# A change to a kernel

A Trainium2 kernel in raw Bass. Each change is traced through the code before it is run; then its result is given, and at the end why.

## The inputs

From the reference program:

~~~python
D_MODEL = 1024
BATCH = 1
SEQ = 512
DEPTH = 1
GRID_W = 64
CTX_LEN = 256
D_MIX = D_MODEL
D_FOURIER = D_MIX // 2
FOURIER_GROUPS = 4
FOURIER_GD = D_FOURIER // FOURIER_GROUPS
D_RG = D_MIX - D_FOURIER
RG_HEADS = 8
RG_HD = D_RG // RG_HEADS
D_IN = D_FOURIER + 2 * D_RG
CONV_W = 4
CONV_PAD_LO = 2
CONV_PAD_HI = CONV_W - 1 - CONV_PAD_LO
RG_C = 8.0
N_EXPERTS = 32
TOP_K = 4
D_FF = D_MODEL
SWIGLU_LIMIT = 7.0
SWIGLU_ALPHA = 1.702
MOE_BLOCK = 256
N_MOD = 6
EPS = 1e-6
kernel_name = 'hybrid_fourier_rglru_moe_dit'
_drawn_inputs = setup_inputs
def setup_inputs(seed: int = 0) -> dict:
    key = jax.random.key(seed)
    ks = jax.random.split(key, 32)
    def nrm(k, shape, scale):
        return jax.random.normal(k, shape, jnp.float32) * scale
    u = jax.random.uniform(ks[14], (DEPTH, 2, D_RG), jnp.float32, 0.9, 0.999)
    a0 = u ** (1.0 / RG_C)
    rg_lam = jnp.log(a0) - jnp.log1p(-a0)
    return {
        'x': nrm(ks[0], (BATCH, SEQ, D_MODEL), 1.0),
        'c': nrm(ks[1], (BATCH, D_MODEL), 1.0),
        'ctx': nrm(ks[2], (BATCH, CTX_LEN, D_MODEL), 1.0),
        'c_ctx': nrm(ks[3], (D_MODEL,), 1.0),
        'w_mod': nrm(ks[4], (DEPTH, D_MODEL, N_MOD * D_MODEL), 0.5 * D_MODEL ** -0.5),
        'b_mod': nrm(ks[5], (DEPTH, N_MOD * D_MODEL), 0.02),
        'g_norm_mix': 1.0 + nrm(ks[6], (DEPTH, D_MODEL), 0.02),
        'g_norm_ffn': 1.0 + nrm(ks[7], (DEPTH, D_MODEL), 0.02),
        'w_in': nrm(ks[8], (DEPTH, D_MODEL, D_IN), D_MODEL ** -0.5),
        'w_fourier': nrm(ks[9], (DEPTH, FOURIER_GROUPS, FOURIER_GD, FOURIER_GD), FOURIER_GD ** -0.5),
        'conv_w': nrm(ks[10], (DEPTH, CONV_W, D_RG), CONV_W ** -0.5),
        'conv_b': nrm(ks[11], (DEPTH, D_RG), 0.02),
        'rg_w_a': nrm(ks[12], (DEPTH, 2, RG_HEADS, RG_HD, RG_HD), RG_HD ** -0.5),
        'rg_b_a': nrm(ks[13], (DEPTH, 2, D_RG), 0.02),
        'rg_w_x': nrm(ks[15], (DEPTH, 2, RG_HEADS, RG_HD, RG_HD), RG_HD ** -0.5),
        'rg_b_x': nrm(ks[16], (DEPTH, 2, D_RG), 0.02),
        'rg_lam': rg_lam,
        'g_out_fourier': 1.0 + nrm(ks[17], (DEPTH, D_FOURIER), 0.02),
        'g_out_rg': 1.0 + nrm(ks[18], (DEPTH, D_RG), 0.02),
        'w_out': nrm(ks[19], (DEPTH, D_MIX, D_MODEL), D_MIX ** -0.5),
        'w_router': nrm(ks[20], (DEPTH, D_MODEL, N_EXPERTS), D_MODEL ** -0.5),
        'b_router': nrm(ks[21], (DEPTH, N_EXPERTS), 0.01),
        'w_gate_up': nrm(ks[22], (DEPTH, N_EXPERTS, D_MODEL, 2 * D_FF), D_MODEL ** -0.5),
        'b_gate_up': nrm(ks[23], (DEPTH, N_EXPERTS, 2 * D_FF), 0.01),
        'w_down': nrm(ks[24], (DEPTH, N_EXPERTS, D_FF, D_MODEL), D_FF ** -0.5),
        'b_down': nrm(ks[25], (DEPTH, N_EXPERTS, D_MODEL), 0.01),
        'g_final': 1.0 + nrm(ks[26], (D_MODEL,), 0.02),
    }
def setup_inputs(seed=0):
    import zlib
    import numpy as np
    out = dict(_drawn_inputs(seed))
    spreads = {}
    factors = {'g_norm_mix': 5.076,
     'g_norm_ffn': 3.339,
     'rg_b_a': 8.0,
     'rg_b_x': 8.0,
     'g_out_fourier': 6.766,
     'g_out_rg': 7.54,
     'b_router': 21.202,
     'b_gate_up': 22.649,
     'b_down': 64.0,
     'g_final': 7.827}
    for name, (base, spread) in spreads.items():
        noise = np.random.default_rng([zlib.crc32(name.encode()), seed]).standard_normal(out[name].shape)
        drawn = base * np.exp(spread * noise) if base else spread * noise
        out[name] = jnp.asarray(drawn.astype(out[name].dtype))
    for name, factor in factors.items():
        out[name] = (out[name] * factor).astype(out[name].dtype)
    return out
~~~

## The kernel

This version passes the check below. Parts that the changes do not touch are left out, as marked.

~~~python
import numpy as np
import concourse.bass as bass
from concourse import mybir
from contextlib import ExitStack
F32 = mybir.dt.float32
F32R = mybir.dt.float32r
BF16 = mybir.dt.bfloat16
I32 = mybir.dt.int32
U32 = mybir.dt.uint32
ALU = mybir.AluOpType
ACT = mybir.ActivationFunctionType
AX = mybir.AxisListType
P = 128
D = 1024
KD = D // P
NL, NC = 512, 256
TL, TC = NL // P, NC // P
DF = 512
DR = 512
GT = DF // P
RT = DR // P
# ... lines 22 to 25 left out
CH = 512
# ... lines 27 to 29 left out
CG = 2
# ... lines 31 to 42 left out
KB = 1024
COLS = {}
# ... lines 45 to 48 left out
    COLS[_name] = (_at, _at + _n)
    _at += _n
NCOL = _at
# ... lines 52 to 88 left out
def build(nc, x, ctx, w_mod, b_mod, w_in, w_fourier, rg_w_a, rg_w_x, w_out, w_router, b_router,
          wgu, bias_rows, wd, g_norm_ffn, g_final, cols, cst, dft, out):
    h_dram = nc.dram_tensor("h_rows", (NL, D), F32, kind="Internal").ap()
    y_dram = nc.dram_tensor("out_parts", (NL * CG, YW), F32, kind="Internal").ap()
    with ExitStack() as stack:
        base = 16512
        RING = base
        SLOT = [RING + 16 * KB * i for i in range(6)]
        ZA = RING + 96 * KB
        ZB = ZA + 24 * KB
        ZD = ZB + 22 * KB
        ZX = ZD + 32 * KB
        SM = ZX + 16 * KB
        SBUF_END = 229344
        def at(name, shape, off, dt=F32):
            return nc.alloc_sbuf_tensor_at(name, shape, dt, offset=off)
# ... lines 105 to 111 left out
        ps = stack.enter_context(nc.psum_tensor("ps", [P, 8, 512], F32))
        def sem(name):
            return stack.enter_context(nc.semaphore(name))
        wm_first = [at("wm_0", [P, 2, 2 * D], ZD), at("wm_1", [P, 2, 2 * D], ZD + 16 * KB),
                    at("wm_2", [P, 2, 2 * D], SLOT[3]), at("wm_3", [P, 2, 2 * D], SLOT[4])]
        wm_rest = [at("wm_a", [P, KD, CH], ZD), at("wm_b", [P, KD, CH], ZD + 16 * KB)]
        x_in = at("x_in", [P, TL, D], ZX)
        c_in = at("c_in", [P, TC, D], ZB)
        xs_c = at("xs_c", [P, TC, D], ZB + 8 * KB)
        junk = at("junk", [P, D], ZB + 16 * KB)
        wf = at("wf", [P, GT, P], ZB + 20 * KB)
        xs_l = at("xs_l", [P, TL, D], SLOT[5])
        win = [at(f"win_{i}", [P, KD, CH], SLOT[(4, 1, 2)[i]]) for i in range(3)]
        hT_l = at("hT_l", [P, KD, NL], ZA)
        hT_c = at("hT_c", [P, KD, NC], ZA + 16 * KB)
        hT_l_hi = at("hT_l_hi", [P, KD, NL], SLOT[0], F32R)
        hT_l_lo = at("hT_l_lo", [P, KD, NL], ZA, F32R)
        hT_c_hi = at("hT_c_hi", [P, KD, NC], SLOT[5], F32R)
        hT_c_lo = at("hT_c_lo", [P, KD, NC], ZA + 16 * KB, F32R)
        win_hi = [at(f"win_hi_{i}", [P, KD, P], SLOT[3] + 4 * KB * i, F32R) for i in range(4)]
        win_lo = [at(f"win_lo_{i}", [P, KD, CH], SLOT[(4, 1, 2)[i]], F32R) for i in range(3)]
        gnf = at("gnf", [P, D], SLOT[5] + 12 * KB)
        bc = at("bc", [P, 4, D], ZX)
        mod_rows = at("mod_rows", [2, 2 * D], ZB)
        fold = [at("f_even", [P, GT, NL // 2], SLOT[5]), at("f_odd", [P, GT, NL // 2], SLOT[5] + 4 * KB)]
# ... lines 137 to 143 stand in the diff
        cv = at("cv", [P, NX - 3], ZB + 6400)
        NB = NC + NL
        xc = at("xc", [P, RT, NB], ZB + 9600)
        gelu = at("gelu", [P, RT, NL], ZA + 16 * KB)
        Am = at("Am", [P, 2, RT, NB], SLOT[0])
        Um = at("Um", [P, 2, RT, NB], SLOT[1] + 8 * KB)
        Rm = at("Rm", [P, RT, NB], SLOT[3])
# ... lines 151 to 160 stand in the diff
        hT2 = [at(f"hT2_{i}", [P, KD, P], SLOT[5] + 4 * KB * i) for i in range(2)]
        junk2 = at("junk2", [P, D], SLOT[5] + 8 * KB)
        RA = ZX
        lg = at("lg", [P, TL, NE], RA)
        ex = at("ex", [P, TL, NE], RA + 512)
        msk = at("msk", [P, TL, NE], RA + 1536)
# ... lines 167 to 175 left out
        lgT = at("lgT", [NE, NL], RA + 5 * KB)
# ... lines 177 to 184 left out
        ring = at("ring", [P, NR, CK, 2, HF], SLOT[0])
        window = [at(f"window_{i}", [P, CK, 2, HF], w) for i, w in enumerate((ZD, ZD + 8 * KB, ZD + 16 * KB, ZD + 24 * KB))]
        xg = at("xg", [P, D], ZB + 16 * KB)
        bias_raw = at("bias_raw", [P, 3 * CH], ZB + 14 * KB)
        bias_w = at("bias_w", [P, 3 * CH], ZB + 8 * KB, F32R)
        gfin = at("gfin", [P, D], ZX + 8 * KB)
        osb = at("osb", [P, YW], ZB + 20 * KB)
# ... lines 192 to 196 left out
        xT = at("xT", [P, KD, M], ZB + 14 * KB)
        y_sb = at("y_sb", [P, TL, D], SLOT[0])
        o_sb = at("o_sb", [P, TL, D], SLOT[2])
        junk3 = at("junk3", [P, D], SLOT[3])
# ... lines 201 to 203 left out
        pc = small("pc", [P, NCOL])
        MM = at("MM", [P, GT, 2, P], SLOT[5] + 12 * KB)
# ... lines 206 to 211 left out
        rsf = small("rsf", [P, 4, TL])
# ... lines 213 to 238 left out
        def col(name):
            a, b = COLS[name]
            return pc[:, a:b]
        def const(name):
            a, b = CST[name]
            return csb[:, a:b]
        ident, ones = const("ident"), const("ones")
        shift_col = sh[:, :, 0:1]
        ffn_gate = bc[:, 3, 0:YW]
        item_no = const("slot")[:, 0:NI]
        wm_v = w_mod.rearrange("(k p) n -> p k n", p=P)
        win_v = w_in.rearrange("(k p) n -> p k n", p=P)
        wo_v = w_out.rearrange("(k p) n -> p k n", p=P)
        rows = lambda a: a.rearrange("(t p) d -> p t d", p=P)
        names = """ld_cols ld_cst ld_wf ld_ctx ld_x ld_wm0 ld_wm1 ld_wm2 ld_wm3 ld_win0 ld_win1 ld_win2 ld_wbd
            ld_zm0 ld_zm1 ld_bc ld_gnf ld_wo0 ld_wo1 ld_wr ld_bias dve_step act_step
            bias_hi csil_ready mod_done mod_copied mod_turned zeroed t_done t_by_act t_by_dve
# ... lines 256 to 263 stand in the diff
            gate_free lg_turned dve_u slot_used moved_a moved_b meta_done at_done xt_done
            bias_used held g_ready act_ready sel_ready idx_ready cur_ready pick_ready s_sig aT_ready
            xT_ready o_copied gathered scattered ssq_out
            rt_out out_ready stored"""
        S = {n: sem(n) for n in names.split()}
        w_ld = [sem(f"w_loaded_{c}") for c in range(NCH)]
        def load_chunk(sp, c, e, p):
            s = bass.ds((p * NCH + c) & (NR - 1), 1)
            src = wgu[e, c, :, :] if c < NGU else wd[e, c - NGU, :, :]
            sp.dma_start(ring[:, s, :, :, :].rearrange("p s k g n -> p (s k g n)"), src).then_inc(w_ld[c], 16)
# ... lines 274 to 276 left out
        ROW_SUMS = (0, 1, 4, 5, 6, 7)
# ... lines 278 to 283 left out
        def pair(i):
            return ps[:, 2 * i:2 * i + 2, :].rearrange("p b n -> p (b n)")
# ... lines 286 to 292 left out
        def fourier_pair(t):
            return pair((2, 3, 1, 2)[t])
# ... lines 295 to 300 left out
        def _(sp):
            def load(dst, src, name, n=16):
                sp.dma_start(dst, src).then_inc(S[name], 16)
            load(pc[:, :], cols, "ld_cols")
            load(csb[:, :], cst, "ld_cst")
            load(c_in[:, :, :], rows(ctx), "ld_ctx")
            load(x_in[:, :, :], rows(x), "ld_x")
            for i in range(4):
                load(wm_first[i][:, :, :], wm_v[:, 2 * i:2 * i + 2, 0:2 * D], f"ld_wm{i}")
            load(win[1][:, :, :], win_v[:, :, CH:2 * CH], "ld_win1")
            load(wf[:, :, :], w_fourier.rearrange("g i j -> i g j"), "ld_wf")
            sp.wait_ge(S["zeroed"], BC_ZERO)
            load(bc[0:1, :, :].rearrange("p a d -> p (a d)"), b_mod[2 * D:6 * D].partition_broadcast(1), "ld_bc")
            for i in range(8):
# ... lines 315 to 318 left out
                load(wm_rest[i % 2][:, :, :], wm_v[:, :, (4 + i) * CH:(5 + i) * CH], f"ld_zm{i % 2}")
                if i == 1:
                    load(win[2][:, :, :], win_v[:, :, 2 * CH:3 * CH], "ld_win2")
                    sp.wait_ge(S["zeroed"], WBD_ZERO)
                    for a, w in enumerate((rg_w_a, rg_w_x)):
                        v = w.rearrange("d (t s) i j -> s i (d t) j", s=2)
                        for h in range(2):
                            load(wbd[64 * h:64 * h + 64, a, :, 64 * h:64 * h + 64], v[h], "ld_wbd")
                if i == 2:
                    sp.wait_ge(S["mod_done"], 4)
                    load(win[0][:, :, :], win_v[:, :, 0:CH], "ld_win0")
                    load(wr[:, :, :], w_router.rearrange("(k p) e -> p k e", p=P), "ld_wr")
                    load(br[0:NE, 0:1], b_router.rearrange("(e o) -> e o", o=1), "ld_wr")
            sp.wait_ge(S["z_ready"], 7)
            load(wo[0][:, :, :], wo_v[:, 0:4, :], "ld_wo0")
            sp.wait_ge(S["f_done"], GT)
            load(dft_sb[:, 0, :, :], dft[0].rearrange("(m p) n -> p m n", p=P), "ld_wf")
            load(dft_sb[:, 1, :, :], dft[1].rearrange("(m p) n -> p m n", p=P), "ld_wf")
            sp.wait_ge(S["y_done"], 4)
# ... lines 338 to 362 stand in the diff
            sp.wait_ge(S["h_stored"], 16 * TL)
            sp.wait_ge(S["gathered"], 16)
            load_chunk(sp, 8, 0, 0)
            load_chunk(sp, 9, 0, 0)
            sp.wait_ge(S["table_ready"], 1)
# ... lines 368 to 370 left out
            def load_expert(i, ahead, ahead_of_last):
                e = sp.value_load(order_i[0:1, bass.ds(i, 1)], min_val=0, max_val=NE - 1)
                for c in range(NCH):
# ... lines 374 to 380 left out
                    load_chunk(sp, c, e, i)
# ... lines 382 to 386 left out
            load(gfin[:, :], g_final.partition_broadcast(P), "ld_gnf")
# ... lines 388 to 396 left out
        def _(pool):
            nc.gpsimd.memset(wbd[:, :, :, :], 0.0).then_inc(S["zeroed"], 1)
            pool.wait_ge(S["ld_cst"], 16)
            nc.gpsimd.tensor_copy(beforeb[:, :], const("before"))
            nc.gpsimd.tensor_copy(onesb[:, :], ones).then_inc(S["bf_ready"], 1)
            pool.wait_ge(S["xs_ready"], TC + TL)
            nc.gpsimd.memset(bc[:, :, :], 0.0).then_inc(S["zeroed"], 1)
            def win_part(j):
                pool.wait_ge(S["win_hi_ready"], j + 1)
                raw, hi, lo = win_tile(j)
                nc.gpsimd.tensor_tensor(lo, raw, hi[:, :, :].bitcast(F32), ALU.subtract).then_inc(S["win_lo_ready"], 1)
# ... lines 408 to 410 left out
            for i in range(2):
                nc.gpsimd.memset(xp[i][:, 0:PAD_LO], 0.0)
                nc.gpsimd.memset(xp[i][:, PAD_LO + NC:PAD_LO + NC + 3], 0.0)
# ... lines 414 to 418 left out
            for k in range(KD):
                pool.wait_ge(S["hc_t"], k + 1)
                last = nc.gpsimd.tensor_tensor(hT_c_lo[:, k, :], hT_c[:, k, :], hT_c_hi[:, k, :].bitcast(F32), ALU.subtract)
# ... lines 422 to 424 left out
            for n in range(2 * RT):
                d, t = n // RT, n % RT
                pool.wait_ge(S["a_ready"], n + 1)
                if n == 0:
                    pool.wait_ge(S["conv_done"], RT)
                if n >= 2:
                    pool.wait_ge(S["w_ready"], n - 1)
# ... lines 432 to 439 stand in the diff
            pool.wait_ge(S["bias_hi"], 1)
            nc.gpsimd.tensor_tensor(bias_w[P // 2:P, :], bias_raw[P // 2:P, :], bias_w[P // 2:P, :].bitcast(F32),
                                    ALU.subtract).then_inc(S["bias_ready"], 1)
            pool.wait_ge(S["bias_ready"], 1)
            nc.gpsimd.memset(xg[:, :], 0.0).then_inc(S["xg_zero"], 1)
            pool.wait_ge(S["xg_zero"], 1)
            pool.wait_ge(S["h_stored"], 16 * TL)
            last_row = pool.to_reg(NL - 1)
            last_part = pool.to_reg(NL * CG - 1)
# ... lines 449 to 453 left out
            pool.wait_ge(S["x2_ready"], TL)
            pool.dma_start(y_dram.rearrange("(t p j) d -> p t (j d)", p=P, j=CG), xl[:, :, :]).then_inc(S["scattered"], 16)
            pool.wait_ge(S["table_ready"], 1)
            n = pool.value_load(n_items[0:1, 0:1], min_val=NE, max_val=NI)
            def scatter(b):
                pool.wait_ge(S["cur_ready"], b + 1)
                pool.wait_ge(S["o_copied"], b + 1)
# ... lines 461 to 470 left out
                        pool.wait_ge(S["xt_done"], b + 1)
                        pool.nop(nofuse=True)
                        gather()
                    with pool.If(b == n):
                        scatter(b)
# ... lines 476 to 481 stand in the diff
            def norm(t0, t1, src, name):
                act.wait_ge(S[name], 16)
                for t in range(t0, t1):
                    if t:
                        act.wait_ge(S["ssq_in"], t)
                    A(junk[:, :], src[:, t - t0, :], ACT.Square, accum_out=ss[:, t:t + 1]).then_inc(S["ssq_in"], 1)
                act.wait_ge(S["ssq_in"], t1)
                A(ss[:, t0:t1], ss[:, t0:t1], ACT.Sqrt, bias=const("eps"), scale=1.0 / D).then_inc(S["root_in"], 1)
            act.wait_ge(S["ld_cst"], 16)
            norm(0, TC, c_in, "ld_ctx")
            norm(TC, TC + TL, x_in, "ld_x")
            def evac_T(u):
                act.wait_ge(S["t_done"], u + 1)
                A(T_unit(u), ps[:, u % 4, :], ACT.Copy).then_inc(S["t_by_act"], 1)
            for u in range(0, TU, 2):
                evac_T(u)
            def win_part(j):
# ... lines 499 to 504 left out
                raw, hi, lo = win_tile(j)
                A(hi[:, :, :], raw, ACT.Copy).then_inc(S["win_hi_ready"], 1)
# ... lines 507 to 511 left out
            for k in range(KD):
                A(hT_l_hi[:, k, :], hT_l[:, k, :], ACT.Identity, bias=sh[:, k, 0:1], scale=sc[:, k, 0:1]).then_inc(S["hl_by_act"], 1)
            for k in range(KD):
                A(hT_c_hi[:, k, :], hT_c[:, k, :], ACT.Identity, bias=sh[:, k, 1:2], scale=sc[:, k, 1:2]).then_inc(S["hc_hi"], 1)
            act.wait_ge(S["zeroed"], EDGES_ZERO)
            for t in range(RT):
# ... lines 518 to 520 left out
                A(xp[t % 2][:, PAD_LO:PAD_LO + NC], ps[:, t % 2, 0:NC], ACT.Copy)
                A(xp[t % 2][:, NC + 5:NC + 5 + NL], ps[:, 2 + t % 2, :], ACT.Copy).then_inc(S["xr_copied"], 1)
                win_part(4 + t)
            for t in range(RT):
                act.wait_ge(S["gr_done"], t + 1)
                win_part(8 + t)
                A(gelu[:, t, :], ps[:, 4 + t, :], ACT.Gelu_apprx_tanh).then_inc(S["gelu_done"], 1)
            act.wait_ge(S["sp_ready"], 1)
            A(sp_t[:, 2, :], sp_t[:, 1, :], ACT.Exp, scale=-1.0).then_inc(S["sp_ready"], 1)
            for g in range(GT):
                act.wait_ge(S["f_done"], g + 1)
                A(upper[:, g, :], ps[:, 4 + g, NL // 2:], ACT.Copy).then_inc(S["f_upper"], 1)
            for d in range(2):
                for t in range(RT):
                    n = 2 * (RT * d + t)
                    act.wait_ge(S["gate_mm"], n + 1)
                    if d == 1 and t == 0:
                        act.wait_ge(S["root_ready"], RT)
                        act.wait_ge(S["ix_ready"], 2 * RT)
                    A(Rm[:, t, :], pair(n % 2)[:, NC:NC + NB], ACT.Sigmoid,
                      bias=pc[:, COLS["b_a"][0] + RT * d + t:COLS["b_a"][0] + RT * d + t + 1]).then_inc(S["sig_done"], 1)
                    act.wait_ge(S["gate_mm"], n + 2)
                    A(Um[:, d, t, :], pair((n + 1) % 2)[:, NC:NC + NB], ACT.Sigmoid,
                      bias=pc[:, COLS["b_x"][0] + RT * d + t:COLS["b_x"][0] + RT * d + t + 1]).then_inc(S["sig_done"], 1)
                if d == 0:
                    act.wait_ge(S["sp_ready"], 3)
                for t in range(RT):
                    m = RT * d + t
                    act.wait_ge(S["sig_done"], 2 * m + 1)
                    A(Am[:, d, t, :], Rm[:, t, :], ACT.Exp, scale=nsp[:, 0, m:m + 1]).then_inc(S["a_ready"], 1)
                for t in range(RT):
                    m = RT * d + t
                    act.wait_ge(S["a_ready"], m + 1)
                    A(Rm[:, t, :], Rm[:, t, :], ACT.Tanh, scale=nsp[:, 1, m:m + 1]).then_inc(S["th_ready"], 1)
                if d == 1:
# ... lines 556 to 593 stand in the diff
                    act.wait_ge(S["ssq_ffn"], t)
                A(junk2[:, :], xl[:, t, :], ACT.Square, accum_out=ss[:, t:t + 1]).then_inc(S["ssq_ffn"], 1)
            def root_x2(t):
                act.wait_ge(S["ssq_ffn"], t + 1)
                A(rsf[:, 3, t:t + 1], ss[:, t:t + 1], ACT.Sqrt, bias=const("eps"), scale=1.0 / D).then_inc(S["rt_ffn"], 1)
            def copy_hT2(t):
# ... lines 600 to 602 left out
                A(hT2[t % 2][:, :, :].rearrange("p k n -> p (k n)"), pair(2 + t % 2), ACT.Copy).then_inc(S["ht_copied"], 1)
# ... lines 604 to 608 left out
            A(sh[:, :, 0], ps[:, 1, 256:256 + KD], ACT.Copy)
# ... lines 610 to 615 left out
            for t in range(TL):
                last = A(ex[:, t, :], lg[:, t, :], ACT.Exp, bias=rs8[:, t:t + 1])
            last.then_inc(S["ex_ready"], 1)
            for c in range(NW):
                act.wait_ge(w_ld[c], 16)
                A(window[c][:, :, :, :], ring_chunk(c, 0), ACT.Copy).then_inc(S["moved_a"], 1)
            def copy_aT(h, b):
                act.wait_ge(S["at_done"], 2 * b + 1 + h)
                A(aT[:, h, :, :].rearrange("p i n -> p (i n)"), ps[:, 3, h * GW:(h + 1) * GW], ACT.Copy).then_inc(S["aT_ready"], 1)
            def sigmoid(h, b):
                act.wait_ge(S["g_ready"], 2 * b + 1 + h)
                A(sg[:, :], gb[:, :], ACT.Sigmoid, scale=ALPHA).then_inc(S["s_sig"], 1)
            def move(c, p, b):
# ... lines 629 to 631 left out
                A(window[c % NW][:, :, :, :], ring_chunk(c, p), ACT.Copy).then_inc(S["moved_b"], 1)
            act.wait_ge(S["table_ready"], 1)
            n = act.value_load(n_items[0:1, 0:1], min_val=NE, max_val=NI)
            with act.Fori(0, NI) as b:
                with act.If(b < n):
                    p = act.value_load(item_p[0:1, bass.ds(b, 1)], min_val=0, max_val=NE - 1)
                    A(table_kept[:, :], ones[:, 0:1], ACT.Sigmoid)
# ... lines 639 to 646 left out
            def square_out(t):
# ... lines 648 to 650 left out
                A(junk3[:, :], y_sb[:, t, :], ACT.Square, accum_out=ss[:, t:t + 1]).then_inc(S["ssq_out"], 1)
            def root_out(t):
                act.wait_ge(S["ssq_out"], t + 1)
                A(rsf[:, 1, t:t + 1], ss[:, t:t + 1], ACT.Sqrt, bias=const("eps"), scale=1.0 / D).then_inc(S["rt_out"], 1)
# ... lines 655 to 658 left out
        def _(dve):
            V = nc.vector
            steps = [0]
            def link(ins):
                steps[0] += 1
                ins.then_inc(S["dve_step"], 1)
                dve.wait_ge(S["dve_step"], steps[0])
# ... lines 666 to 671 left out
            V.tensor_tensor(sp_t[:, 1, :], sp_t[:, 0, :], col("lam"), ALU.max).then_inc(S["sp_ready"], 1)
# ... lines 673 to 685 left out
            for q in range(4):
                V.tensor_copy(mod_rows[:, q * CH:(q + 1) * CH], ps[32 * q:32 * q + 2, 6, :]).then_inc(S["mod_copied"], 1)
# ... lines 688 to 697 left out
            for k in range(KD):
# ... lines 699 to 701 left out
                V.tensor_tensor(hT_l_lo[:, k, :], hT_l[:, k, :], hT_l_hi[:, k, :].bitcast(F32), ALU.subtract).then_inc(S["hl_by_dve"], 1)
# ... lines 703 to 732 left out
            dve.wait_ge(S["sp_ready"], 2)
# ... lines 734 to 745 left out
            V.tensor_scalar(nsp[:, 1, :], q_, RG_C, None, ALU.mult).then_inc(S["sp_ready"], 1)
# ... lines 747 to 767 left out
            def ix(d):
                for t in range(RT):
                    dve.wait_ge(S["sig_done"], 2 * (RT * d + t) + 2)
                    V.tensor_tensor(Um[:, d, t, :], Um[:, d, t, :], xc[:, t, :], ALU.mult).then_inc(S["ix_ready"], 1)
            def weigh(d):
                for t in range(RT):
                    m = RT * d + t
                    dve.wait_ge(S["q_ready"], m + 1)
                    dve.wait_ge(S["th_ready"], m + 1)
                    V.scalar_tensor_tensor(Rm[:, t, :], Qm[m % 2][:, :], 1.0, Rm[:, t, :], ALU.add, ALU.mult).then_inc(S["w_ready"], 1)
            def drive(d):
                for t in range(RT):
                    m = RT * d + t
                    dve.wait_ge(S["root_ready"], m + 1)
                    V.tensor_tensor(Um[:, d, t, :], Um[:, d, t, :], Rm[:, t, :], ALU.mult).then_inc(S["ix_ready"], 1)
            def scan(d):
                for t in range(RT):
                    a, u = Am[:, d, t, :], Um[:, d, t, :]
                    if t == 0:
                        dve.wait_ge(S["ix_ready"], 2 * RT * (d + 1))
                        if d == 1:
                            dve.wait_ge(S["a_ready"], 2 * RT)
                    if d == 0:
                        link(V.tensor_tensor_scan(u[:, 0:NC], a[:, 0:NC], u[:, 0:NC], 0.0, ALU.mult, ALU.add))
                        link(V.tensor_tensor_scan(u[:, NC:], a[:, NC:], u[:, NC:], u[:, NC - 1:NC], ALU.mult, ALU.add))
                    else:
                        link(V.tensor_tensor_scan(u[:, 0:NC][:, ::-1], a[:, 0:NC][:, ::-1], u[:, 0:NC][:, ::-1], 0.0, ALU.mult, ALU.add))
                        link(V.tensor_tensor_scan(u[:, NC:][:, ::-1], a[:, NC:][:, ::-1], u[:, NC:][:, ::-1], u[:, 0:1], ALU.mult, ALU.add))
            f_fold(0, 3)
            f_fold(3, 4)
            ix(0)
            for i in range(4):
                y_copy(i)
            weigh(0)
            drive(0)
# ... lines 803 to 829 stand in the diff
            dve.wait_ge(S["ld_x"], 32)
# ... lines 831 to 839 stand in the diff
                dve.wait_ge(S["pr_read"], t + 1)
                V.tensor_tensor(xl[:, t, :], xl[:, t, :], Fb[:, t, :], ALU.add).then_inc(S["x2_ready"], 1)
            def ffn_norm(t):
                dve.wait_ge(S["rt_ffn"], t + 1)
                link(V.reciprocal(rsf[:, 3, t:t + 1], rsf[:, 3, t:t + 1]))
                V.scalar_tensor_tensor(h_sb[:, t, :], xl[:, t, :], rsf[:, 3, t:t + 1], bc[:, 2, :], ALU.mult, ALU.mult).then_inc(S["h_ready"], 1)
# ... lines 846 to 850 left out
            dve.wait_ge(S["rsf_ready"], 2)
# ... lines 852 to 862 left out
            V.tensor_copy(bc[M:P, 3, 0:YW], bc[M:P, 3, YW:D])
            def pick_slots(b, e):
                return V.scalar_tensor_tensor(sel[:, :, :], const("slot").unsqueeze(1).to_broadcast([P, TL, P]),
# ... lines 866 to 872 left out
            def pick_expert(b):
                V.tensor_scalar(pick[:, :].rearrange("p (j m) -> p j m", j=CG), const("expert_of_row").unsqueeze(2).to_broadcast([P, CG, M]),
# ... lines 875 to 880 left out
            def hold_numbers(v):
                V.scalar_tensor_tensor(idx_h[:, :], idx_n[:, :], float(CG), const("part"), ALU.mult, ALU.add)
# ... lines 883 to 950 left out
            V.memset(osb[:, :], 0.0).then_inc(S["o_copied"], 1)
# ... lines 952 to 967 left out
            V.tensor_scalar(table[:, 3 * NI + NE:3 * NI + 2 * NE], const("expert")[0:NE, :], place[:, 3:4], blocks[:, 0:1], ALU.is_gt, ALU.mult).then_inc(S["ended_ready"], 1)
# ... lines 969 to 1005 left out
            with dve.Fori(0, NI) as b:
                with dve.If(b < n):
# ... lines 1008 to 1011 left out
                        dve.wait_ge(S["slot_used"], NCH * b + c - NW + 1)
                        move(c, p)
                    def first_of_next(c):
                        dve.wait_ge(S["slot_used"], NCH * b + NCH + c - NW + 1)
                        move(c, p_next)
# ... lines 1017 to 1022 stand in the diff
                    swiglu(0, b)
                    second(8)
                    second(9)
                    swiglu(1, b)
                    dve.wait_ge(S["scattered"], 16 * b + 32)
                    V.tensor_copy(idx_c[:, :], idx_h[:, :]).then_inc(S["cur_ready"], 1)
                    dve.wait_ge(S["bias_used"], b + 1)
# ... lines 1030 to 1035 left out
                    V.scalar_tensor_tensor(osb[:, :], ps[:, 2, :], gate_h[:, 0:1], ffn_gate, ALU.mult, ALU.mult).then_inc(S["o_copied"], 1)
                    first_of_next(3)
            dve.wait_ge(S["ld_gnf"], 32)
            def scaled(t):
                dve.wait_ge(S["rt_out"], t + 1)
                link(V.reciprocal(rsf[:, 1, t:t + 1], rsf[:, 1, t:t + 1]))
                V.scalar_tensor_tensor(o_sb[:, t, :], y_sb[:, t, :], rsf[:, 1, t:t + 1], gfin[:, :], ALU.mult, ALU.mult).then_inc(S["out_ready"], 1)
# ... lines 1043 to 1045 left out
        def _(pe):
            MMUL = nc.tensor.matmul
# ... lines 1048 to 1082 left out
            def project(j, bank, h_hi, h_lo, n, waits=False):
                raw, hi, lo = win_tile(j)
# ... lines 1085 to 1092 left out
            def latents(j, bank, waits=False):
                return project(j, bank, hT_l_hi, hT_l_lo, NL, waits)
# ... lines 1095 to 1107 left out
            for g in range(GT):
                pe.wait_ge(S["gelu_done"], g + 1)
                latents(8 + g, 4 + g).then_inc(S["f_done"], 1)
            def gates(d):
                for t in range(RT):
                    for a in range(2):
# ... lines 1114 to 1118 left out
                        if n >= 2:
                            pe.wait_ge(S["sig_done"], n - 1)
                        if n == 2 * RT:
                            pe.wait_ge(S["y_copied"], 4)
                        v = pair(n % 2)
                        MMUL(v[:, NC:2 * NC], wbd[:, a, RT * d + t, :], xc[:, t, 0:NC], start=True, stop=True)
                        MMUL(v[:, 2 * NC:], wbd[:, a, RT * d + t, :], xc[:, t, NC:], start=True, stop=True).then_inc(S["gate_mm"], 1)
            def z_sum(j, i):
                if j >= 2:
                    pe.wait_ge(S["bc_ready"], j - 1)
                pe.wait_ge(S["z_ready"], i + 1)
                MMUL(ps[:, 2 + i % 2, :], ones, bc[:, i // 2, (i % 2) * CH:(i % 2 + 1) * CH], start=True, stop=True).then_inc(S["z_done"], 1)
            gates(0)
            pe.wait_ge(S["f_copied"], 2)
            pe.wait_ge(S["sig_done"], 2 * RT)
            for s in range(2):
                for m in range(TL // 2):
                    for g in range(GT):
                        last = MMUL(ps[:, 4 + 2 * s + m, g * P:(g + 1) * P], fold[s][:, g, m * P:(m + 1) * P], MM[:, g, s, :],
                                    start=True, stop=True)
                        if s and m == 0:
                            last = MMUL(ps[0:1, 2, g * P:(g + 1) * P], upper[:, g, 0:1], MM[:, g, 0, :], start=True, stop=True)
                    last.then_inc(S["y_done"], 1)
            pe.wait_ge(S["y_copied"], 4)
            pe.wait_ge(S["ld_wf"], 48)
            for g in range(GT):
                for s in range(2):
                    for m in range(TL // 2):
                        last = MMUL(ps[:, 4 + g, :], Y[:, s, m, g * P:(g + 1) * P], dft_sb[:, s, m, :],
                                    start=(m == 0 and s == 0), stop=(m == 1 and s == 1))
# ... lines 1149 to 1158 stand in the diff
                    for g in range(GT):
                        last = MMUL(ps[:, 0, TL * i + t:TL * i + t + 1], sq(g, t), ones[:, 0:1], start=(g == 0), stop=(g == GT - 1))
# ... lines 1161 to 1188 stand in the diff
            project_fourier(2)
            pe.wait_ge(S["pf_copied"], 1)
# ... lines 1191 to 1197 stand in the diff
                if t >= 3:
                    pe.wait_ge(S["pr_read"], t - 2)
                project_recurrent(t)
            def turn_h(t):
                pe.wait_ge(S["h_ready"], t + 1)
                if t < 2:
# ... lines 1204 to 1206 left out
                for k in range(KD):
                    last = nc.tensor.transpose(pair(2 + t % 2)[:, k * P:(k + 1) * P], h_sb[:, t, k * P:(k + 1) * P], ident)
                    if k % 4 == 3:
                        last.then_inc(S["ht_done"], 1)
            def route(t):
                pe.wait_ge(S["ht_copied"], t + 1)
                for k in range(KD):
                    last = MMUL(ps[0:NE, lg_bank(t), t * P:(t + 1) * P], wr[:, k, :], hT2[t % 2][:, k, :], start=(k == 0), stop=(k == KD - 1))
                last.then_inc(S["lg_done"], 1)
            def shift_columns():
                pe.wait_ge(S["z_ready"], 4)
                for k in range(KD):
                    MMUL(ps[:, 1, 256 + k:257 + k], bc[:, 1, k * P:(k + 1) * P], ones[:, 0:1], start=True, stop=True)
            def route_shift():
                for k in range(KD):
                    MMUL(ps[0:NE, 0, 3 * P:3 * P + 1], wr[:, k, :], shift_col[:, k, :], start=(k == 0), stop=(k == KD - 1))
# ... lines 1223 to 1260 left out
            MMUL(ps[0:NE, 6, 0:NE], ones[0:NE, 0:NE], later[:, :], start=True, stop=True).then_inc(S["place_turned"], 1)
            pe.wait_ge(S["blocks_ready"], 1)
            MMUL(ps[0:NE, 4, 0:1], later[:, :], blocks[:, :], start=True, stop=True).then_inc(S["begin_done"], 1)
# ... lines 1264 to 1270 left out
            MMUL(ps[:, 5, 0:3 * NI + 2 * NE + 1], ones[0:NE, :], table[:, :], start=True, stop=True).then_inc(S["items_done"], 1)
# ... lines 1272 to 1274 left out
            def bias(bank):
                return MMUL(ps[:, bank, :], pick[:, :], bias_w[:, bank * CH:(bank + 1) * CH], start=True, stop=False)
            def gate_up(h, k0, k1, b):
                for k in range(k0, k1):
# ... lines 1279 to 1281 left out
                    for j in range(CG):
                        last = MMUL(ps[M * j:M * (j + 1), h, :].rearrange("m (g n) -> m g n", g=2), xT[:, k, :],
# ... lines 1284 to 1286 left out
            def down(h, k0, k1, b):
                for k in range(k0, k1):
# ... lines 1289 to 1292 left out
                    for y in range(CG):
                        last = MMUL(ps[M * y:M * (y + 1), 2, :], aT[:, h, i, M * j:M * (j + 1)],
# ... lines 1295 to 1305 left out
            n = pe.value_load(n_items[0:1, 0:1], min_val=NE, max_val=NI)
            with pe.Fori(0, NI) as b:
                with pe.If(b < n):
                    pe.wait_ge(S["gate_free"], b + 1)
                    slots_meta(b + 2)
# ... lines 1311 to 1321 stand in the diff
                    down(0, 0, 4, b)
                    act_to_channels(1, b)
                    rows_to_channels(16 * b + 32)
                    pe.wait_ge(S["aT_ready"], 2 * b + 2)
                    down(1, 0, 4, b)
_PERM = serpentine_order()
def expert_biases(b_gate_up, b_down):
    gu = np.asarray(b_gate_up)[0].reshape(NE, 2, 2, CG, GW).transpose(3, 0, 2, 1, 4).reshape(CG, NE, 2 * CH)
    dn = np.asarray(b_down)[0].reshape(NE, CG, YW).transpose(1, 0, 2)
    rows = np.concatenate([gu, dn], axis=2).reshape(CG * NE, 3 * CH)
    return np.ascontiguousarray(np.concatenate([rows, rows]))
# ... lines 1333 to 1335 left out
def down_chunks(w):
    v = np.asarray(w)[0].reshape(NE, NCH - NGU, CK, P, D)
    return np.ascontiguousarray(v.transpose(0, 1, 3, 2, 4)).reshape(NE, NCH - NGU, P, CK * D)
def kernel(x, c, ctx, c_ctx, w_mod, b_mod, g_norm_mix, g_norm_ffn, w_in, w_fourier, conv_w,
# ... lines 1340 to 1346 left out
    cols = {"c": tiles(c), "c_ctx": tiles(c_ctx), "g_mix": tiles(g_norm_mix), "b_shift": tiles(bm[:D]),
            "b_scale": tiles(bm[D:2 * D]), "conv_w": tiles(conv_w), "conv_b": tiles(conv_b), "b_a": tiles(rg_b_a),
            "b_x": tiles(rg_b_x), "lam": tiles(rg_lam), "g_f": tiles(g_out_fourier), "g_r": tiles(g_out_rg)}
    cst, dft = constants()
    arrays = {
# ... lines 1352 to 1356 left out
        "cols": a(np.concatenate([cols[k] for k in COLS], axis=1)), "cst": cst, "dft": dft,
# ... lines 1358 to 1361 left out
    out = nc.dram_tensor("out_rows", (NL, D), F32, kind="ExternalOutput").ap()
    build(nc, *args, out)
    r = run_bass_kernel_spmd(nc, [{f"in_{k}": v for k, v in arrays.items()}], core_ids=[0])
    got = np.empty((1, NL, D), np.float32)
    got[0, _PERM] = r.results[0]["out_rows"]
    return got
~~~

## The check

Each version is built for the chip and then run in the instruction-level simulator with its race detector on. The run must end, and the outputs must be finite and agree with the reference within bounds. A version can fail by a data race, a semaphore race, a deadlock, NaN or inf, wrong values, a read of memory that it has not written, or a refusal by the build. The simulator fills memory that was never written with NaN and refuses most reads of bytes that still belong to an earlier tile. The race detector takes semaphore waits and drains, with what follows from them, as order. Queue order serves between TensorE's matmuls and transposes, except in the row-tile case below; on another engine it does not order a compute instruction's write after an earlier compute instruction's read, whatever the distance. It also counts as data races, when nothing orders them, two engines on one PSUM bank and 32-partition quadrant, reads included; two matmuls from different row tiles of one tiling mode into one bank and quadrant; and two Pool instructions in which different Q7 cores both read or both write the same 16 partitions, the cores being counted from each operand's start partition. A wait on an engine's compute instruction covers its earlier compute instructions. Most reads of SBUF or PSUM bytes last written under another tensor's name are refused, padding included.

## Change 1, to the kernel above

~~~diff
--- before.py
+++ after.py
@@ -137,7 +137,7 @@
         upper = at("f_upper", [P, GT, NL // 2], SLOT[5] + 8 * KB)
         dft_sb = at("dft_sb", [P, 2, TL // 2, NL], SLOT[4])
         Y = at("Y", [P, 2, TL // 2, DF], ZA)
-        catF = [at("catF_hi", [P, GT, NL], SLOT[5], F32R), at("catF_lo", [P, GT, NL], ZB, F32R)]
+        catF = at("catF", [P, GT, NL], SLOT[5])
         NX = PAD_LO + NC + 1 + PAD_LO + NL + 1
         LAT0 = NC + 3
         xp = [at(f"xp_{i}", [P, NX], ZB + 3200 * i) for i in range(2)]
@@ -151,10 +151,9 @@
         Qm = [at(f"Qm_{i}", [P, NB], ZB + 3200 * i) for i in range(2)]
         sqF = at("sqF", [P, GT, NL], ZB + 9600)
         wo = [at("wo_f", [P, GT, D], ZD), at("wo_r", [P, RT, D], ZD + 16 * KB)]
-        wo_f_hi = at("wo_f_hi", [P, 2, GT, CH], ZA, F32R)
-        wo_f_lo = at("wo_f_lo", [P, GT, D], ZD, F32R)
-        catR = at("catR", [P, RT, NL], ZA + 16 * KB)
-        x_raw = at("x_raw", [P, TL, D], SLOT[3])
+        wo_r_hi = at("wo_r_hi", [P, 2, RT, CH], SLOT[0], F32R)
+        wo_r_lo = at("wo_r_lo", [P, RT, D], ZD + 16 * KB, F32R)
+        catR = [at("catR_hi", [P, RT, NL], ZA + 16 * KB, F32R), at("catR_lo", [P, 2, RT, NB], SLOT[1] + 8 * KB, F32R)]
         xl = at("xl", [P, TL, D], ZA)
         Fb = at("Fb", [P, TL, D], SLOT[4])
         h_sb = at("h_sb", [P, TL, D], SLOT[4])
@@ -256,8 +255,8 @@
             root_in film_ready bf_ready ssq_in xs_ready hl_by_act hl_by_dve
             hc_hi hc_t hc_lo hl_t win_hi_ready win_lo_ready mm_done mm_copied xr_done xr_copied conv_done
             gr_done gelu_done f_done f_upper f_copied gate_mm sig_done z_ready z_done bc_ready y_done y_copied
-            dft_done cf_copied ssf_done sp_ready ix_ready a_ready th_ready q_ready w_ready root_ready
-            rg_ready sqr_ready ssr_done root_heads rsf_ready cf_lo catR_ready
+            dft_done sqF_ready cf_copied ssf_done sp_ready ix_ready a_ready th_ready q_ready w_ready root_ready
+            rg_ready sqr_ready ssr_done root_heads rsf_ready catR_hi_ready catR_lo_ready
             wo_hi_ready wo_lo_ready pf_done pf_copied pr_done pr_read x2_ready ssq_ffn rt_ffn lg_copied
             h_ready h_stored blocks_ready place_ready place_turned begin_done ended_ready items_done ht_done ht_copied lg_done
             tok_picked tok_done m8_ready ex_ready mask_ready pos_done table_ready xg_zero bias_ready
@@ -338,25 +337,25 @@
             load(gnf[:, :], g_norm_ffn.partition_broadcast(P), "ld_gnf")
             sp.wait_ge(S["z_ready"], 8)
             load(wo[1][:, :, :], wo_v[:, 4:8, :], "ld_wo1")
-            sp.wait_ge(S["ix_ready"], 4 * RT)
-            load(x_raw[:, :, :], rows(x), "ld_x")
+            sp.wait_ge(S["dft_done"], GT)
+            load(xl[:, :, :], rows(x), "ld_x")
             sp.wait_ge(S["ssf_done"], 1)
             load(bias_raw[:, :], bias_rows, "ld_bias")
             def store_h(t):
                 sp.wait_ge(S["h_ready"], t + 1)
                 sp.dma_start(h_dram[t * P:(t + 1) * P, :], h_sb[:, t, :]).then_inc(S["h_stored"], 16)
-            sp.wait_ge(S["ssr_done"], 1)
+            sp.wait_ge(S["pf_done"], TL)
+            load_chunk(sp, 6, 0, 0)
+            load_chunk(sp, 7, 0, 0)
+            store_h(0)
+            store_h(1)
+            sp.wait_ge(S["pr_done"], TL)
             for c in range(4):
                 load_chunk(sp, c, 0, 0)
-            store_h(0)
-            store_h(1)
+            store_h(2)
+            store_h(3)
             load_chunk(sp, 4, 0, 0)
             load_chunk(sp, 5, 0, 0)
-            sp.wait_ge(S["x2_ready"], 2)
-            load_chunk(sp, 6, 0, 0)
-            load_chunk(sp, 7, 0, 0)
-            store_h(2)
-            store_h(3)
             sp.wait_ge(S["lg_done"], TL)
             load_chunk(sp, 10, 0, 0)
             load_chunk(sp, 11, 0, 0)
@@ -432,8 +431,8 @@
                 nc.gpsimd.tensor_tensor(Qm[n % 2][:, :], Am[:, d, t, :], Am[:, d, t, :], ALU.mult).then_inc(S["q_ready"], 1)
             def wo_part(n):
                 pool.wait_ge(S["wo_hi_ready"], n + 1)
-                nc.gpsimd.tensor_tensor(wo_f_lo[:, :, n * CH:(n + 1) * CH], wo[0][:, :, n * CH:(n + 1) * CH],
-                                        wo_f_hi[:, n, :, :].bitcast(F32), ALU.subtract).then_inc(S["wo_lo_ready"], 1)
+                nc.gpsimd.tensor_tensor(wo_r_lo[:, :, n * CH:(n + 1) * CH], wo[1][:, :, n * CH:(n + 1) * CH],
+                                        wo_r_hi[:, n, :, :].bitcast(F32), ALU.subtract).then_inc(S["wo_lo_ready"], 1)
             wo_part(0)
             wo_part(1)
             pool.wait_ge(S["wo_lo_ready"], 2)
@@ -476,6 +475,17 @@
         @block.scalar
         def _(act):
             A = nc.scalar.activation
+            def copy_sums(j0, j1):
+                for j in range(j0, j1):
+                    i = ROW_SUMS[j]
+                    act.wait_ge(S["z_done"], j + 1)
+                    A(bc[:, i // 2, (i % 2) * CH:(i % 2 + 1) * CH], ps[:, 2 + i % 2, :], ACT.Copy).then_inc(S["bc_ready"], 1)
+            def root_heads(i):
+                act.wait_ge(S[("ssf_done", "ssr_done")[i]], 1)
+                A(rsf[:, 2 + i, :], ps[:, 0, TL * i:TL * (i + 1)], ACT.Sqrt, bias=const("eps"), scale=1.0 / DF).then_inc(S["root_heads"], 1)
+            def copy_fourier(t):
+                act.wait_ge(S["pf_done"], t + 1)
+                A(Fb[:, t, :], fourier_pair(t), ACT.Copy, scale=rsf[:, 0, t:t + 1]).then_inc(S["pf_copied"], 1)
             act.wait_ge(S["ld_cols"], 16)
             a0 = COLS["c"][0]
             A(sp_t[:, 0:2, :].rearrange("p a b -> p (a b)"), pc[:, a0:a0 + 2 * KD], ACT.Sigmoid).then_inc(S["act_step"], 1)
@@ -556,38 +566,29 @@
                     act.wait_ge(S["ix_ready"], 3 * RT)
                     for g in range(GT):
                         act.wait_ge(S["dft_done"], g + 1)
-                        A(sqF[:, g, :], ps[:, 4 + g, :], ACT.Square)
-                        A(catF[0][:, g, :], ps[:, 4 + g, :], ACT.Copy, scale=pc[:, COLS["g_f"][0] + g:COLS["g_f"][0] + g + 1]).then_inc(S["cf_copied"], 1)
+                        A(sqF[:, g, :], ps[:, 4 + g, :], ACT.Square).then_inc(S["sqF_ready"], 1)
+                    for g in range(GT):
+                        A(catF[:, g, :], ps[:, 4 + g, :], ACT.Copy, scale=pc[:, COLS["g_f"][0] + g:COLS["g_f"][0] + g + 1]).then_inc(S["cf_copied"], 1)
+                    copy_sums(0, 2)
                 for t in range(RT):
                     m = RT * d + t
                     act.wait_ge(S["w_ready"], m + 1)
                     A(Rm[:, t, :], Rm[:, t, :], ACT.Sqrt).then_inc(S["root_ready"], 1)
-            def copy_sums(j0, j1):
-                for j in range(j0, j1):
-                    i = ROW_SUMS[j]
-                    act.wait_ge(S["z_done"], j + 1)
-                    A(bc[:, i // 2, (i % 2) * CH:(i % 2 + 1) * CH], ps[:, 2 + i % 2, :], ACT.Copy).then_inc(S["bc_ready"], 1)
-            def root_heads(i):
-                act.wait_ge(S[("ssf_done", "ssr_done")[i]], 1)
-                A(rsf[:, 2 + i, :], ps[:, 0, TL * i:TL * (i + 1)], ACT.Sqrt, bias=const("eps"), scale=1.0 / DF).then_inc(S["root_heads"], 1)
-            def copy_fourier(t):
-                act.wait_ge(S["pf_done"], t + 1)
-                A(Fb[:, t, :], fourier_pair(t), ACT.Copy, scale=rsf[:, 0, t:t + 1]).then_inc(S["pf_copied"], 1)
-            copy_sums(0, 4)
             root_heads(0)
-            copy_sums(4, 6)
+            copy_sums(2, len(ROW_SUMS))
             act.wait_ge(S["rsf_ready"], 1)
             copy_fourier(0)
             copy_fourier(1)
             for t in range(RT):
                 act.wait_ge(S["rg_ready"], t + 1)
                 A(Um[:, 1, t, NC:], Um[:, 0, t, NC:], ACT.Square).then_inc(S["sqr_ready"], 1)
-                A(catR[:, t, :], Um[:, 0, t, NC:], ACT.Copy, scale=pc[:, COLS["g_r"][0] + t:COLS["g_r"][0] + t + 1]).then_inc(S["catR_ready"], 1)
+                A(catR[0][:, t, :], Um[:, 0, t, NC:], ACT.Copy, scale=pc[:, COLS["g_r"][0] + t:COLS["g_r"][0] + t + 1]).then_inc(S["catR_hi_ready"], 1)
             copy_fourier(2)
             copy_fourier(3)
             act.wait_ge(S["ld_bias"], 16)
             A(bias_w[:, :], bias_raw[:, :], ACT.Copy).then_inc(S["bias_hi"], 1)
             root_heads(1)
+            act.wait_ge(S["rsf_ready"], 2)
             def square_x2(t):
                 act.wait_ge(S["x2_ready"], t + 1)
                 if t:
@@ -803,27 +804,23 @@
             scan(0)
             z_chunk(7)
             ix(1)
-            def round_wo():
-                dve.wait_ge(S["ld_wo0"], 16)
-                dve.wait_ge(S["dft_done"], GT)
-                for n in range(2):
-                    V.tensor_copy(wo_f_hi[:, n, :, :], wo[0][:, :, n * CH:(n + 1) * CH]).then_inc(S["wo_hi_ready"], 1)
-            round_wo()
             weigh(1)
-            dve.wait_ge(S["w_ready"], 2 * RT)
-            for g in range(GT):
-                dve.wait_ge(S["cf_copied"], g + 1)
-                V.scalar_tensor_tensor(catF[1][:, g, :], ps[:, 4 + g, :], pc[:, COLS["g_f"][0] + g:COLS["g_f"][0] + g + 1],
-                                       catF[0][:, g, :].bitcast(F32), ALU.mult, ALU.subtract).then_inc(S["cf_lo"], 1)
             drive(1)
             scan(1)
-            for t in range(RT):
-                link(V.tensor_tensor(Um[:, 0, t, NC:], Um[:, 0, t, NC:], Um[:, 1, t, NC:], ALU.add))
-                V.tensor_tensor(Um[:, 0, t, NC:], Um[:, 0, t, NC:], gelu[:, t, :], ALU.mult).then_inc(S["rg_ready"], 1)
+            dve.wait_ge(S["ld_wo1"], 16)
+            for n in range(2):
+                V.tensor_copy(wo_r_hi[:, n, :, :], wo[1][:, :, n * CH:(n + 1) * CH]).then_inc(S["wo_hi_ready"], 1)
             def rstd_heads(i):
                 dve.wait_ge(S["root_heads"], i + 1)
                 V.reciprocal(rsf[:, i, :], rsf[:, 2 + i, :]).then_inc(S["rsf_ready"], 1)
             rstd_heads(0)
+            for t in range(RT):
+                link(V.tensor_tensor(Um[:, 0, t, NC:], Um[:, 0, t, NC:], Um[:, 1, t, NC:], ALU.add))
+                V.tensor_tensor(Um[:, 0, t, NC:], Um[:, 0, t, NC:], gelu[:, t, :], ALU.mult).then_inc(S["rg_ready"], 1)
+            for t in range(RT):
+                dve.wait_ge(S["catR_hi_ready"], t + 1)
+                V.scalar_tensor_tensor(catR[1][:, 0, t, NC:], Um[:, 0, t, NC:], pc[:, COLS["g_r"][0] + t:COLS["g_r"][0] + t + 1],
+                                       catR[0][:, t, :].bitcast(F32), ALU.mult, ALU.subtract).then_inc(S["catR_lo_ready"], 1)
             dve.wait_ge(S["bc_ready"], len(ROW_SUMS))
             dve.wait_ge(S["ld_gnf"], 16)
             link(V.scalar_tensor_tensor(bc[:, 2, :], bc[:, 2, :], 1.0, gnf[:, :], ALU.add, ALU.mult))
@@ -831,9 +828,7 @@
             def gated_fourier(t):
                 dve.wait_ge(S["pf_copied"], t + 1)
                 link(V.tensor_tensor(Fb[:, t, :], Fb[:, t, :], bc[:, 0, :], ALU.mult))
-                if t == 0:
-                    dve.wait_ge(S["pf_done"], TL)
-                link(V.tensor_tensor(xl[:, t, :], x_raw[:, t, :], Fb[:, t, :], ALU.add))
+                link(V.tensor_tensor(xl[:, t, :], xl[:, t, :], Fb[:, t, :], ALU.add))
             def residual(t):
                 dve.wait_ge(S["pr_done"], t + 1)
                 V.scalar_tensor_tensor(Fb[:, t, :], pair(1 + t % 3), rsf[:, 1, t:t + 1], bc[:, 0, :], ALU.mult, ALU.mult).then_inc(S["pr_read"], 1)
@@ -1017,6 +1012,7 @@
                     second(4)
                     second(5)
                     dve.wait_ge(S["gathered"], 16 * b + 16)
+                    dve.wait_ge(S["o_copied"], b + 1)
                     hold_numbers(b + 1)
                     numbers(b + 2)
                     pick_tokens(b + 2, e)
@@ -1149,10 +1145,10 @@
                 last.then_inc(S["dft_done"], 1)
                 if g == 1:
                     gates(1)
+            pe.wait_ge(S["sig_done"], 4 * RT)
             def sum_rows(j0, j1):
                 for j in range(j0, j1):
                     z_sum(j, ROW_SUMS[j])
-            pe.wait_ge(S["sig_done"], 4 * RT)
             sum_rows(0, 2)
             def square_sums(i, sq, name):
                 for t in range(TL):
@@ -1161,28 +1157,32 @@
                 last.then_inc(S[name], 1)
             def project_fourier(t):
                 for n in range(2):
-                    out = fourier_pair(t)[:, n * CH:(n + 1) * CH]
+                    for k in range(GT):
+                        last = MMUL(fourier_pair(t)[:, n * CH:(n + 1) * CH], catF[:, k, t * P:(t + 1) * P], wo[0][:, k, n * CH:(n + 1) * CH],
+                                    start=(k == 0), stop=(k == GT - 1))
+                last.then_inc(S["pf_done"], 1)
+            def project_recurrent(t):
+                out = pair(1 + t % 3)
+                for n in range(2):
                     if t == 0:
                         pe.wait_ge(S["wo_lo_ready"], n + 1)
-                    for k in range(GT):
-                        hi, lo = [c[:, k, t * P:(t + 1) * P] for c in catF]
-                        w_h, w_l = wo_f_hi[:, n, k, :], wo_f_lo[:, k, n * CH:(n + 1) * CH]
-                        MMUL(out, hi, w_h, start=(k == 0), stop=False)
-                        MMUL(out, hi, w_l, start=False, stop=False)
-                        last = MMUL(out, lo, w_h, start=False, stop=(k == GT - 1))
-                last.then_inc(S["pf_done"], 1)
-            def project_recurrent(t):
+                    for k in range(RT):
+                        hi = catR[0][:, k, t * P:(t + 1) * P]
+                        MMUL(out[:, n * CH:(n + 1) * CH], hi, wo_r_hi[:, n, k, :], start=(k == 0), stop=False)
+                        MMUL(out[:, n * CH:(n + 1) * CH], hi, wo_r_lo[:, k, n * CH:(n + 1) * CH], start=False, stop=False)
                 for n in range(2):
                     for k in range(RT):
                         if t == 0 and n == 0:
-                            pe.wait_ge(S["catR_ready"], k + 1)
-                        last = MMUL(pair(1 + t % 3)[:, n * CH:(n + 1) * CH], catR[:, k, t * P:(t + 1) * P], wo[1][:, k, n * CH:(n + 1) * CH],
-                                    start=(k == 0), stop=(k == RT - 1))
+                            pe.wait_ge(S["catR_lo_ready"], k + 1)
+                        last = MMUL(out[:, n * CH:(n + 1) * CH], catR[1][:, 0, k, NC + t * P:NC + (t + 1) * P], wo_r_hi[:, n, k, :],
+                                    start=False, stop=(k == RT - 1))
                 last.then_inc(S["pr_done"], 1)
-            pe.wait_ge(S["cf_lo"], GT)
+            pe.wait_ge(S["sqF_ready"], GT)
+            square_sums(0, lambda g, t: sqF[:, g, t * P:(t + 1) * P], "ssf_done")
+            pe.wait_ge(S["cf_copied"], GT)
+            pe.wait_ge(S["ld_wo0"], 16)
             project_fourier(0)
             sum_rows(2, 4)
-            square_sums(0, lambda g, t: sqF[:, g, t * P:(t + 1) * P], "ssf_done")
             project_fourier(1)
             sum_rows(4, 6)
             pe.wait_ge(S["bc_ready"], len(ROW_SUMS))
@@ -1191,7 +1191,7 @@
             project_fourier(3)
             pe.wait_ge(S["sqr_ready"], RT)
             square_sums(1, lambda g, t: Um[:, 1, g, NC + t * P:NC + (t + 1) * P], "ssr_done")
-            pe.wait_ge(S["ld_wo1"], 16)
+            pe.wait_ge(S["catR_hi_ready"], RT)
             pe.wait_ge(S["ld_wr"], 32)
             for t in range(TL):
                 pe.wait_ge(S["pf_copied"], (3, TL, 2)[t] if t < 3 else TL)
@@ -1311,11 +1311,11 @@
                     pe.wait_ge(S["pick_ready"], b + 1)
                     bias(0)
                     bias(1)
-                    pe.wait_ge(S["o_copied"], b + 1)
-                    bias(2).then_inc(S["bias_used"], 1)
                     pe.wait_ge(S["xT_ready"], b + 1)
                     gate_up(0, 0, 8, b)
                     gate_up(1, 0, 4, b)
+                    pe.wait_ge(S["o_copied"], b + 1)
+                    bias(2).then_inc(S["bias_used"], 1)
                     act_to_channels(0, b)
                     gate_up(1, 4, 8, b)
                     pe.wait_ge(S["aT_ready"], 2 * b + 1)
~~~

### Trace

1. Hunks in order.
 - Tensors: `catF` becomes one F32 tile at SLOT[5]. `wo_r_hi` is placed at SLOT[0] and `wo_r_lo` at ZD+16K. `catR` becomes hi (ZA+16K) and lo (over Um). `x_raw`, `wo_f_hi` and `wo_f_lo` go.
 - Semaphores: `sqF_ready`, `catR_hi_ready`, `catR_lo_ready` are new; `cf_lo`, `catR_ready` go.
 - SP: x goes straight into `xl` after `dft_done`; chunk loads 0 to 7 and the h stores are reordered.
 - Pool: `wo_part` splits `wo[1]`.
 - Act: helpers move up; squares and catF copies split; `copy_sums(0, 2)` before the last roots; one wait on `rsf_ready` 2.
 - DVE: `round_wo` and the catF_lo loop go; `wo_r_hi` and catR_lo are added; `gated_fourier` works in place; the loop gains an `o_copied` wait.
 - PE: single fourier product, split recurrent product, `square_sums(0)` moved, `bias(2)` moved.

2. `catF` is 4·512·4 = 8 KiB over f_even and f_odd. PE read those folds before `y_done`, and Act writes catF only after `dft_done` 1 to 4, later on PE. Every reader names `catF`. Both operands of `project_fourier` are F32; `wo[0]` is waited by `ld_wo0`. PSUM: fourier_pair(0) is banks 4 and 5, which Act reads twice; PE waits `cf_copied` GT, whose increments follow all the squares. This closes.

3. `sqF` at ZB+9600 lies on `xc`. Act waits `ix_ready` 12 (ix(0) 4, drive(0) 8, ix(1) 12), so DVE is finished with xc. Act's `gate_mm` waits reach 16, so gates(1) is finished too. PE reads sqF after `sqF_ready` 4. `bias_raw` at ZB+14K follows `ssf_done`, and `bias_w` at ZB+8K follows `ld_bias`. Closed.

4. Can SP overwrite live bytes with `xl` at ZA..ZA+16K? `Y` fills the first 8 KiB, read last by the dft products, hence the wait `dft_done` GT. `hT_l_lo` there was read by PE earlier still. The other 8 KiB, with gelu, starts at ZA+16K, where xl ends. DVE waits `ld_x` 32 before reading. The old `pf_done` wait guarded `wo_f_hi`, which no longer exists.

5. `wo_r_hi` is 2·4·512·4 = 16 KiB over Am (24 KiB from SLOT[0]). Am readers are Pool's squares, waited by weigh through `q_ready` 8, and DVE's scans, each wrapped in `link`. Act's Am writes are covered by `a_ready` 8. The new copies come after scan(1), so the overwrite is ordered by waits, not queue position. DVE waits `ld_wo1`.

6. Pool's in-place split: part 0 reads `wo[1]` columns 0..511 and `wo_r_hi[:, 0]`, then writes the same columns as `wo_r_lo`. DVE's reading of these columns ended at `wo_hi_ready` 1; DVE's second copy uses columns 512..1023. PE waits `wo_lo_ready` n+1 at t=0 before each n. Names and F32R dtypes agree. Closed.

7. `catR[0]` tile t occupies gelu tile t. DVE reads gelu t, increments `rg_ready` to t+1, and Act writes afterwards. For t=0 and t=3 the offsets match (2 KiB per tile in both). `catR[1]` has Um's shape, so `[:, 0, t, NC:]` is Um's own bytes. Act squares and copies Um before `catR_hi_ready` t+1, and DVE overwrites only after that wait. Is any Um read left over these bytes? `square_sums(1)` reads Um[:, 1], written by Act as Um, so there is none. PE reads lo columns 256+128t..384+128t, ending at 768 = NB for t=3, after `catR_lo_ready` k+1.

8. Accumulation in `project_recurrent`: for n=0 and n=1 the hi products start separate banks, then lo adds into each with start=False. Only one `start` touches each bank per t, so the whole-bank bit clearing that the Trainium skill's PSUM page describes destroys nothing. Bank reuse: t=0 on 2,3 waits `pf_copied` 3; t=1 on 4,5 waits 4; t=2 on 6,7 waits 2 and by then 4 has passed; t=3 waits `pr_read` 1.

9. Row sums: z_sum j=0,1 use banks 2,3 after `sig_done` 16. j=2 waits `bc_ready` 1, j=3 waits 2, j=4 waits 3, j=5 waits 4. Act copies 0,1 before the roots and 2..5 after `root_heads(0)`. Is there a cycle? PE reaches z_sum 0 without needing the roots; Act passes `dft_done`, copies, then roots; `ssf_done` needs only sqF. `root_heads(0)` reads bank 0, and PE next writes it after `sqr_ready` 4, later on Act. No cycle.

10. `rstd_heads(0)` needs `root_heads` 1 and gives `rsf_ready` 1, then Act makes `pf_copied` 1, then PE projects tile 3. DVE before it waits only `ld_wo1`, which SP issues after `z_ready` 8. The catR_lo loop waits on Act, whose copy_fourier(0), (1) need pf_done 1 and 2, both free. The call of `rstd_heads(1)` is in left-out lines; DVE's printed wait on `rsf_ready` 2 before the residual results needs it there. Act's new wait for 2 comes after `root_heads(1)`, so Act has supplied its input.

11. Chunk loads. Ring chunks are 8 KiB, so 6,7 fill SLOT[3] over Rm. `pf_done` 4 follows `pf_copied` 1, hence `rsf_ready` 1, which follows drive(1) on DVE, the last reader of Rm. Chunks 0..3 fill SLOT[0] and SLOT[1], over wo_r_hi, the Am tail and catR_lo; chunks 4,5 fill SLOT[2] over the rest of catR_lo and Um[1]. All wait `pr_done` 4. The window copies over ZD wait `w_ld`, so they inherit this order. `store_h(0)` before `pr_done` 4 cannot block: h 0 needs `pr_done` 2, and no printed PE, Act or DVE wait on that path needs chunks.

12. `Fb` over dft_sb: Act writes after `pf_done` 1, past every dft read. In place, `xl` and `Fb` are under `link` in `gated_fourier`, so residual's overwrite of Fb is ordered. `h_sb` over Fb follows `rt_ffn`, which follows `x2_ready`. Closed.

13. Loop, b=0: `bias(2)` waits `o_copied` 1, given by the osb memset. DVE's own wait is 1 too. For b=1 both want 2, given by the osb product at the end of b=0; for the last b=n-1 they want n, given in b=n-2. PE finishes gate_up(0) and half of gate_up(1) first, touching banks 0,1 only; `bias(2)` then starts bank 2 after DVE's read, before the first `down`. DVE waits `bias_used` b+1 after swiglu(1), while PE issued it before act_to_channels(0): no cycle.

14. Does moving that PE wait drop an order that DVE needed? `hold_numbers(b + 1)` rewrites idx_h and, by its name, the held gate values, which the osb product of b-1 read through `gate_h`. The new DVE wait `o_copied` b+1 restores exactly that order, and the idx_c copy precedes it too. The bodies of `numbers` and `pick_tokens` are partly left out; they follow the same wait.

15. No fault was found on the printed lines. The riskiest access is catR_lo written over live Um, closed by `dve.wait_ge(S["catR_hi_ready"], t + 1)`; next is the late `bias(2)`, closed by the added `o_copied` wait. Residual doubt lies in the left-out loop bodies. The forecast is a pass.

Verdict before the run: it passes the check (chance of passing: 86 in 100).

### Result

The version passed the check. It also gave the right result on a Trainium2 chip.

## Why change 1 passed

A near version read memory that it had not written, or went out of bounds:

~~~text
RuntimeError: Attempt to read data for sbuf tensor Am_91 (id: 48) accessed memory that's potentially conflicting with
  - wo_r_hi_99 (line 104, 
~~~

From that version to this one:

~~~diff
--- before.py
+++ after.py
@@ -806,9 +806,9 @@
             ix(1)
             weigh(1)
+            drive(1)
+            scan(1)
             dve.wait_ge(S["ld_wo1"], 16)
             for n in range(2):
                 V.tensor_copy(wo_r_hi[:, n, :, :], wo[1][:, :, n * CH:(n + 1) * CH]).then_inc(S["wo_hi_ready"], 1)
-            drive(1)
-            scan(1)
             def rstd_heads(i):
                 dve.wait_ge(S["root_heads"], i + 1)
~~~

The easiest place to break is `wo_r_hi`, placed at `SLOT[0]` over `Am`. It takes 2·4·512·4 = 16384 bytes. `Am` has two directions of 12288 bytes each, so `wo_r_hi` covers all of direction 0, then tile 0 of direction 1 (12288 to 15360) and 1024 bytes of tile 1. `scan(1)` reads those direction-1 tiles through `a, u = Am[:, d, t, :], Um[:, d, t, :]`.

Here `scan(1)` stands before the two `V.tensor_copy(wo_r_hi[:, n, :, :], ...)`. Each scan goes through `link`, whose `dve.wait_ge(S["dve_step"], steps[0])` makes the reads finish before the overwrite. Queue order alone would not count for that.

The near version differs only in placing `drive(1)` and `scan(1)` after those copies. Its message names a read of `Am_91` conflicting with `wo_r_hi_99`. The message does not print the reading instruction, but a scan of direction 1 is likely. The deciding rule comes from the stated check and this message: bytes last written under another tensor's name may in most reads not be read as the old one. The overlap itself comes from the code. On a chip the near version's scan would take weight values as decay factors (not run).

The trace in hindsight. Step 5 decided it: it names the scans as `Am` readers and their completion through `link` before the copies, though it gives only the two sizes and never counts which tiles of direction 1 are covered.

Step 4 is false in "The other 8 KiB, with gelu, starts at ZA+16K": the second half of `xl` starts at ZA+8K, and only `gelu` starts at ZA+16K. The conclusion stands.

Step 10 is false in "DVE before it waits only `ld_wo1`": `drive(1)` before it waits `root_ready` up to 8, and `scan(1)` waits `ix_ready` 16 and `a_ready` 8.

Step 10 also rests on the left-out call of `rstd_heads(1)`, and step 14 takes the meaning of `hold_numbers` from its name. The pass settles both doubts for this check; the correct chip result shows no harm in that run.

To carry over. When a new tile is laid over an old one in raw Bass, count which old indices its bytes cover and check that the last reader of each, here a later scan on the same engine, has completed by a wait or an explicit drain before the first write, unless that reader is the writing instruction itself, as in Pool's in-place split. Moving that write past a reader needs the same count again.
